# FFN down projection: two more seven-product quads in the second output half, with operand sums overlaid on the activation area and the gain, square and copy steps rescheduled

A Trainium2 kernel in raw Bass, reviewed for correctness before it was run.

## The reference

~~~python
import math
import jax, jax.numpy as jnp
from jax import lax
import numpy as np
D_MODEL = 2048
BATCH = 1
SEQ = 256
DEPTH = 1
N_HEADS = 8
HEAD_DIM = 128
ATTN_DIM = N_HEADS * HEAD_DIM
IDX_HEADS = 16
IDX_DIM = 64
TOPK_MAX = 256
Q_BLOCK = 128
NUM_BUCKETS = 32
MAX_DISTANCE = 128
CONV_CH = 1024
CONV_WIDTH = 31
D_FF = 5632
FFN_RES_WEIGHT = 0.5
EPS = 1e-6
IN_SPLITS = (ATTN_DIM,
             ATTN_DIM,
             ATTN_DIM,
             IDX_HEADS * IDX_DIM,
             IDX_DIM,
             IDX_HEADS,
             2 * CONV_CH,
             2 * D_MODEL)
IN_DIM = int(sum(IN_SPLITS))
IN_OFFSETS = tuple(int(o) for o in np.cumsum(IN_SPLITS)[:-1])
kernel_name = "hybrid_dsa_conformer_gated_macaron"
def rmsnorm(x, g):
    xf = x.astype(jnp.float32)
    y = xf * lax.rsqrt(jnp.mean(xf * xf, axis=-1, keepdims=True) + EPS)
    return (y * g.astype(jnp.float32)).astype(x.dtype)
def layernorm(x, g, b):
    xf = x.astype(jnp.float32)
    mu = jnp.mean(xf, axis=-1, keepdims=True)
    var = jnp.mean(jnp.square(xf - mu), axis=-1, keepdims=True)
    y = (xf - mu) * lax.rsqrt(var + EPS)
    return (y * g.astype(jnp.float32) + b.astype(jnp.float32)).astype(x.dtype)
def swiglu(x, wg, wu, wd):
    return (jax.nn.silu(x @ wg) * (x @ wu)) @ wd
def t5_bucket(dist):
    max_exact = NUM_BUCKETS // 2
    n = jnp.maximum(dist, 0)
    nf = jnp.maximum(n, max_exact).astype(jnp.float32)
    large = max_exact + (jnp.log(nf / max_exact) / math.log(MAX_DISTANCE / max_exact)
                         * (NUM_BUCKETS - max_exact)).astype(jnp.int32)
    large = jnp.minimum(large, NUM_BUCKETS - 1)
    return jnp.where(n < max_exact, n, large)
def dsa_attention(q, k, v, q_idx, k_idx, w_idx, rel_bias):
    B, S = q.shape[0], q.shape[1]
    topk = min(TOPK_MAX, S // 4)
    nb = S // Q_BLOCK
    s_pos = jnp.arange(S, dtype=jnp.int32)
    k_idx_f = k_idx.astype(jnp.float32)
    bias_tab = rel_bias.astype(jnp.float32)
    scale = HEAD_DIM ** -0.5
    def to_blocks(a):
        return jnp.moveaxis(a.reshape((B, nb, Q_BLOCK) + a.shape[2:]), 1, 0)
    def block_fn(args):
        qb, qib, wb, t0 = args
        t_pos = t0 + jnp.arange(Q_BLOCK, dtype=jnp.int32)
        dots = jnp.einsum('bthd,bsd->bths', qib.astype(jnp.float32), k_idx_f) * (IDX_DIM ** -0.5)
        score = jnp.einsum('bths,bth->bts', jax.nn.relu(dots), wb.astype(jnp.float32))
        causal = s_pos[None, :] <= t_pos[:, None]
        score = jnp.where(causal[None], score, -jnp.inf)
        _, sel = lax.top_k(score, topk)
        valid = sel <= t_pos[None, :, None]
        k_sel = jax.vmap(lambda kk, ii: kk[ii])(k, sel)
        v_sel = jax.vmap(lambda vv, ii: vv[ii])(v, sel)
        logits = jnp.einsum('bthd,btkhd->bthk', qb.astype(jnp.float32),
                            k_sel.astype(jnp.float32)) * scale
        bias = bias_tab[t5_bucket(t_pos[None, :, None] - sel)]
        logits = logits + jnp.moveaxis(bias, 3, 2)
        logits = jnp.where(valid[:, :, None, :], logits, -jnp.inf)
        p = jax.nn.softmax(logits, axis=-1)
        out = jnp.einsum('bthk,btkhd->bthd', p, v_sel.astype(jnp.float32))
        return out.astype(v.dtype)
    starts = jnp.arange(nb, dtype=jnp.int32) * Q_BLOCK
    out = lax.map(block_fn, (to_blocks(q), to_blocks(q_idx), to_blocks(w_idx), starts))
    return jnp.moveaxis(out, 0, 1).reshape(B, S, ATTN_DIM)
def conv_module(glu_in, dw, dw_b, ln_g, ln_b, w_pw2):
    a, gate = jnp.split(glu_in, 2, axis=-1)
    h = a * jax.nn.sigmoid(gate)
    h = lax.conv_general_dilated(h, dw[:, None, :].astype(h.dtype), window_strides=(1,),
                                 padding=[(CONV_WIDTH - 1, 0)],
                                 dimension_numbers=('NWC', 'WIO', 'NWC'),
                                 feature_group_count=CONV_CH) + dw_b
    h = jax.nn.silu(layernorm(h, ln_g, ln_b))
    return h @ w_pw2
def setup_inputs(seed: int = 0) -> dict:
    key = jax.random.key(seed)
    ks = iter(jax.random.split(key, 32))
    f32 = jnp.float32
    def w(shape, fan_in):
        return jax.random.normal(next(ks), (DEPTH,) + shape, f32) * fan_in ** -0.5
    def gain(n):
        return 1.0 + 0.05 * jax.random.normal(next(ks), (DEPTH, n), f32)
    def small(n, s=0.02):
        return s * jax.random.normal(next(ks), (DEPTH, n), f32)
    x = jax.random.normal(next(ks), (BATCH, SEQ, D_MODEL), f32)
    rel_bias = 0.5 * jax.random.normal(next(ks), (NUM_BUCKETS, N_HEADS), f32)
    return {
        "x": x,
        "rel_bias": rel_bias,
        "ffn1_pre_g": gain(D_MODEL),
        "ffn1_wg": w((D_MODEL, D_FF), D_MODEL),
        "ffn1_wu": w((D_MODEL, D_FF), D_MODEL),
        "ffn1_wd": w((D_FF, D_MODEL), D_FF),
        "ffn1_post_g": gain(D_MODEL),
        "mix_pre_g": gain(D_MODEL),
        "w_in": w((D_MODEL, IN_DIM), D_MODEL),
        "b_gate": small(2 * D_MODEL, 0.1),
        "w_o": w((ATTN_DIM, D_MODEL), ATTN_DIM),
        "conv_dw": w((CONV_WIDTH, CONV_CH), CONV_WIDTH),
        "conv_dw_b": small(CONV_CH),
        "conv_ln_g": gain(CONV_CH),
        "conv_ln_b": small(CONV_CH),
        "w_pw2": w((CONV_CH, D_MODEL), CONV_CH),
        "w_out": w((D_MODEL, D_MODEL), D_MODEL),
        "mix_post_g": gain(D_MODEL),
        "ffn2_pre_g": gain(D_MODEL),
        "ffn2_wg": w((D_MODEL, D_FF), D_MODEL),
        "ffn2_wu": w((D_MODEL, D_FF), D_MODEL),
        "ffn2_wd": w((D_FF, D_MODEL), D_FF),
        "ffn2_post_g": gain(D_MODEL),
    }
def reference(x, rel_bias, ffn1_pre_g, ffn1_wg, ffn1_wu, ffn1_wd, ffn1_post_g,
              mix_pre_g, w_in, b_gate, w_o, conv_dw, conv_dw_b, conv_ln_g, conv_ln_b,
              w_pw2, w_out, mix_post_g, ffn2_pre_g, ffn2_wg, ffn2_wu, ffn2_wd, ffn2_post_g):
    B, S, _ = x.shape
    h = x
    for l in range(DEPTH):
        f = swiglu(rmsnorm(h, ffn1_pre_g[l]), ffn1_wg[l], ffn1_wu[l], ffn1_wd[l])
        h = h + FFN_RES_WEIGHT * rmsnorm(f, ffn1_post_g[l])
        u = rmsnorm(h, mix_pre_g[l])
        proj = u @ w_in[l]
        q, k, v, qi, ki, wi, glu_in, gates = jnp.split(proj, IN_OFFSETS, axis=-1)
        q = q.reshape(B, S, N_HEADS, HEAD_DIM)
        k = k.reshape(B, S, N_HEADS, HEAD_DIM)
        v = v.reshape(B, S, N_HEADS, HEAD_DIM)
        qi = qi.reshape(B, S, IDX_HEADS, IDX_DIM)
        wi = wi * (IDX_HEADS ** -0.5)
        attn = dsa_attention(q, k, v, qi, ki, wi, rel_bias) @ w_o[l]
        conv = conv_module(glu_in, conv_dw[l], conv_dw_b[l], conv_ln_g[l],
                           conv_ln_b[l], w_pw2[l])
        g_attn, g_conv = jnp.split(jax.nn.sigmoid(gates + b_gate[l]), 2, axis=-1)
        mixed = (g_attn * attn + g_conv * conv) @ w_out[l]
        h = h + rmsnorm(mixed, mix_post_g[l])
        f = swiglu(rmsnorm(h, ffn2_pre_g[l]), ffn2_wg[l], ffn2_wu[l], ffn2_wd[l])
        h = h + FFN_RES_WEIGHT * rmsnorm(f, ffn2_post_g[l])
    return h
_drawn_inputs = setup_inputs
def setup_inputs(seed=0):
    import zlib
    import numpy as np
    out = dict(_drawn_inputs(seed))
    spreads = {}
    factors = {'conv_ln_b': 4.273, 'ffn2_post_g': 3.581}
    for name, (base, spread) in spreads.items():
        noise = np.random.default_rng([zlib.crc32(name.encode()), seed]).standard_normal(out[name].shape)
        drawn = base * np.exp(spread * noise) if base else spread * noise
        out[name] = __import__('jax').numpy.asarray(drawn.astype(out[name].dtype))
    for name, factor in factors.items():
        out[name] = (out[name] * factor).astype(out[name].dtype)
    return out
~~~

## The kernel before

This version passed the check below.

Parts that the change does not touch are left out, as marked.

~~~python
import numpy as np
import concourse.bass as bass
from concourse import mybir
from contextlib import ExitStack
P = 128
D = 2048
SEQ = 256
TT = SEQ // P
KT = D // P
FF = 5632
FT = FF // P
CW = 512
EPS = 1e-6
HEADS, HD = 8, 128
IH, IDIM = 16, 64
CONV = 1024
CT = CONV // P
TAPS = 31
PAD = TAPS - 1
TOPK = 64
BUCKETS = 32
RING = 4
SK = 2
BLK = D // CW
KB = CW // P
NH = 2 * BLK
HW = CW // 2
TILED = 3
WARM = 13
MASKED = -1.0e30
TAKEN = -3.0e30
SPAN = 2 * P + P
RELS = 3 * P - 1
Q_AT, K_AT, V_AT, QI_AT = 0, 1024, 2048, 3072
KI_AT = 4096
GLU_AT = KI_AT + IDIM + IH
GATE_AT = GLU_AT + 2 * CONV
NSMALL = IDIM + IH
UP_CHUNKS = FF // CW
UP_SLABS = 2 * KT // SK
DOWN_SLABS = FT // SK
FFN_LEFT = [2, 2]
FFN_SLABS = UP_CHUNKS * UP_SLABS + BLK * DOWN_SLABS
# ... lines 44 to 48 left out
    plan += [(f"pw{i}", 4, i % 2) for i in range(BLK)]
    for i in range(BLK):
        plan += [(f"ga{i}", 8, 0), (f"wo{i}", 4, 1)]
    plan += [(f"out{i}", 8, i % 2) for i in range(BLK)]
    at, freed, table = FFN_SLABS, list(FFN_LEFT), {}
    for name, slabs, buf in plan:
        table[name] = (at, slabs, buf, None if buf is None else freed[buf])
        at += slabs
        if buf is not None:
            freed[buf] += 1
    return table, at, freed
MIX, MIX_END, MIX_FREED = mix_chunks()
SEVEN = (1, 3, 5)
SUMMED = UP_CHUNKS - 1
DOWN_SEVEN = (9, 11, 13, 15, 17, 19)
PLAIN = [q for q in range(DOWN_SLABS) if q not in DOWN_SEVEN]
FRONT = PLAIN[:1] + [q for two in zip(PLAIN[1:], DOWN_SEVEN) for q in two]
REST = [q for q in PLAIN if q not in FRONT]
HALF_SLABS = 2 * DOWN_SLABS
REST2, REST3 = HALF_SLABS + 2 * len(FRONT), HALF_SLABS + 2 * len(FRONT) + len(REST)
CONVERT = {0: (0,), 1: (1,), 2: (2,), 3: (3, 4), 4: (5,), 5: (6,), 6: (7,), 7: (8,), 8: (9,), 10: (10,)}
SEVENS = len(SEVEN) * SUMMED + 2 * len(DOWN_SEVEN)
ASUMS = len(SEVEN) + len(DOWN_SEVEN)
COMBINES = SUMMED + 2
SCRATCH = 2048
M1, M5, M6, M7 = range(4)
C11, C21, C12, C22 = range(4)
S5, S6, S3, S7 = range(4)
P_SUM, R_SUM, Z_SUM = range(3)
def build(nc, x, rel_bias, f1_wg, f1_wu, f1_wd, f1_post, w_in, b_gate, w_o, conv_dw,
          w_pw2, w_out, mix_post, f2_wg, f2_wu, f2_wd, f2_post,
          bucket_rows, x_tiles, columns, bias_scratch, out):
    f32, f32r = mybir.dt.float32, mybir.dt.float32r
    ALU, ACT, AX = mybir.AluOpType, mybir.ActivationFunctionType, mybir.AxisListType
    ctx = ExitStack()
    with ctx:
        at = [nc.sbuf_base + (-nc.sbuf_base) % 64]
        WORD = 2048
        def sb(name, shape, dt=f32, over=None):
            size = 4 * int(np.prod(shape[1:]))
            size += -size % 32
# ... lines 90 to 108 left out
        wlo, _ = sb("wlo", [P, RING, SK * CW], f32r)
        h_hi, o_h = sb("h_hi", [P, FT, SEQ], f32r)
        h_lo, o_hlo = sb("h_lo", [P, FT, SEQ], f32r)
        h_end = at[0]
        h_f, _ = sb("h_f", [P, FT, SEQ], over=o_hlo)
        gpost, o_gpost = sb("gpost", [P, D])
        at[0] += 4 * CW
        nat, o_nat = sb("nat", [P, TT, CW])
        sg, o_sg = sb("sg", [P, TT, CW])
        junk, _ = sb("junk", [P, D], over=o_nat)
        bgate, o_bgate = sb("bgate", [P, 2, CW])
        assert o_bgate == o_sg + 4 * TT * CW
        comb, _ = sb("comb", [P, 4, CW], over=o_sg)
        down_wsum_lo, _ = sb("down_wsum_lo", [P, 3, CW], f32r, over=o_nat - 4 * CW)
        o_dsum = o_act + 4 * TT * 2 * CW
        down_hi, _ = sb("down_hi", [P, len(DOWN_SEVEN), 4, P], f32r, over=o_dsum)
        o_dlo = o_dsum + 16 * P * len(DOWN_SEVEN)
        down_lo, _ = sb("down_lo", [P, len(DOWN_SEVEN), 4, P], f32r, over=o_dlo)
        down_sum, _ = sb("down_sum", [P, len(DOWN_SEVEN), 4, P], over=o_dlo)
        assert o_dlo + 16 * P * len(DOWN_SEVEN) <= o_act + 8 * KT * SEQ
        small, _ = sb("small", [P, TT, NSMALL])
        dwt, _ = sb("dwt", [P, CT, TAPS])
        assert at[0] <= nc.sbuf_usable_end, at[0]
        x_t, _ = sb("x_t", [P, NH, TT, 2, P], over=h_end - 4 * KT * SEQ)
        at[0] = o_h
        asum_hi, _ = sb("asum_hi", [P, len(SEVEN), 4, P], f32r)
        asum_lo, _ = sb("asum_lo", [P, len(SEVEN), 4, P], f32r)
        asum, _ = sb("asum", [P, len(SEVEN), 4, P])
        afull, _ = sb("afull", [P, len(SEVEN), TT, 2, P])
        wsum_lo, _ = sb("wsum_lo", [P, 3, CW], f32r)
        assert at[0] <= o_hlo, at[0]
# ... lines 140 to 172 left out
        banks = ctx.enter_context(nc.psum_tensor("banks", [P, 8, CW], f32))
# ... lines 174 to 185 left out
        def sem(name):
            return ctx.enter_context(nc.semaphore(name))
# ... lines 188 to 226 left out
        ROOT_OF_PHASE = [1, 2 + TT, 3 + 2 * TT]
# ... lines 228 to 233 left out
        PRE = [0, KT, 2 * KT]
        DWB, LNG, LNB = 3 * KT, 3 * KT + CT, 3 * KT + 2 * CT
        NVEC = 3 * KT + 3 * CT
# ... lines 237 to 239 left out
        LAST = [(FFN_SLABS, 1, BLK - 1), (MIX_END, MIX["out3"][2], BLK - 1), (MIX_END + FFN_SLABS, 1, BLK - 1)]
        LAST_ADDS = [(0, 2), (2, 4), (4, 6), (6, 7), (7, 8)]
        LEFT = [FFN_LEFT, MIX_FREED, [n + m for n, m in zip(MIX_FREED, FFN_LEFT)]]
        def seven_before(f, c, i=0):
            return SEVENS * f + len(SEVEN) * (c - 1) + i
        def down_seven(f, half, i=0):
            return SEVENS * f + len(SEVEN) * SUMMED + len(DOWN_SEVEN) * half + i
        def combined_count(f, c, n):
# ... lines 248 to 262 left out
        def _(sp):
            def load(j, src, slabs_done, kts=SK, width=CW, wait=True):
                if wait:
                    sp.wait_ge(lo_ready, slabs_done)
                sp.dma_start(slot_view(raw, j % RING, kts, width), src).then_inc(raw_full[j % RING], 16)
            XT_BEFORE = {0: (0, 1), 1: (1, 2), 2: (2, 3), 3: (3, 5), 4: (5, 7), 5: (7, 8)}
            X_BEFORE = [9, 10, 11, 12]
# ... lines 270 to 275 left out
            def ffn(f):
                base = ffn_base[f]
                def up(it):
                    for j in range(UP_SLABS):
# ... lines 280 to 285 left out
                        load(j, w[:, k:k + SK, bass.ts(it, CW)], base + UP_SLABS * it + j - RING + 1,
                             wait=not (f == 0 and isinstance(it, int) and j < RING))
                def summed(c, group):
                    for j in range(UP_SLABS):
# ... lines 290 to 296 left out
                for n, (o, q) in enumerate(plan):
                    load(n, rows(w_down[f])[:, q * SK:(q + 1) * SK, o * CW:(o + 1) * CW], down0 + n - RING + 1)
            def chunk(name, w, col, width=CW, kts=SK):
                n0, slabs, _, _ = MIX[name]
                for j in range(slabs):
# ... lines 302 to 400 left out
        def _(act):
            act.dma_start(vec[:, 0:NVEC], columns).then_inc(vec_loaded, 16)
            act.wait_ge(zeros_ready, 2)
            nc.scalar.activation(fsq[:, 0, 0:1], minus_half[:], ACT.Copy)
            def hi(j, done, loads, first=False, kts=SK, width=CW):
                act.wait_ge(raw_full[j % RING], 16 * loads)
                if not first:
                    act.wait_ge(mm_done, done)
                elif j == 0:
                    nc.scalar.activation(whi[:, 0, 0:CW], raw[:, 0, 0:CW], ACT.Copy).then_inc(first_tile, 1)
                    nc.scalar.activation(whi[:, 0, CW:SK * CW], raw[:, 0, CW:SK * CW], ACT.Copy).then_inc(hi_ready, 1)
                    return
                nc.scalar.activation(whi[:, j % RING, 0:kts * width], raw[:, j % RING, 0:kts * width],
                                     ACT.Copy).then_inc(hi_ready, 1)
            def act_hi_half(p, h, a=0, b=TT):
                if p == 0:
# ... lines 417 to 471 left out
            def chunk_squares(done, buf, o, t):
                src, last = acc[:, buf, t, :], (done, buf, o) in LAST
                if last and LAST.index((done, buf, o)) != 1:
                    act.wait_ge(last_added, TT * (LAST.index((done, buf, o)) // 2) + t + 1)
                    src = comb[:, C12 + t, :]
                elif last and t == 0:
                    act.wait_ge(tile0_done, LAST.index((done, buf, o)) + 1)
                else:
                    act.wait_ge(mm_done, done)
# ... lines 481 to 486 left out
            def ffn(f):
                base, p = ffn_base[f], 2 * f
                def up0():
# ... lines 490 to 505 left out
                    for j in range(14 if p == 0 else 12, 16):
                        hi_at(j)
                        if j == 14:
                            for i in range(len(SEVEN)):
                                act.wait_ge(asum_ready, ASUMS * f + i + 1)
                                nc.scalar.activation(asum_hi[:, i], asum[:, i], ACT.Copy).then_inc(asumhi_ready, 1)
                def gate_silu(c):
                    act.wait_ge(combined, combined_count(f, c, 5))
# ... lines 514 to 516 left out
                def hidden_copy(c, group):
                    act.wait_ge(h_psum, UP_CHUNKS * f + c + 1)
                    nc.scalar.activation(h_f[:, bass.ds(KB * c, KB), :], spare_blocks(group), ACT.Copy).then_inc(hf_ready, 1)
                def summed(c, group):
                    first = isinstance(c, int) and c == 1
                    for q in range(UP_SLABS // 2):
                        seven = seven_before(f, c, SEVEN.index(q)) if q in SEVEN else None
                        for j in 2 * q, 2 * q + 1:
                            if q in SEVEN and j % 2:
                                act.wait_ge(wsum_ready, 4 * seven + 3)
                            hi(j, base + UP_SLABS * c + j - RING + 1, base // RING + UP_SLABS // RING * c + j // RING + 1)
                        if q in SEVEN:
                            act.wait_ge(wsum_ready, 4 * seven + 4)
                            if not (first and f == 0 and q == SEVEN[0]):
                                act.wait_ge(wsum_used, seven)
                            nc.scalar.activation(wsum_hi[:], wsum[:], ACT.Copy).then_inc(wsumhi_ready, 1)
                        if q == 1 and not first:
                            gate_silu(c - 1)
                        if q == 6:
                            act.wait_ge(wsum_used, seven_before(f, c, len(SEVEN)))
                            if first:
                                act.wait_ge(acc_free[1], freed0[f][1] + 1)
                            else:
                                act.wait_ge(hidden_ready, SUMMED * f + c - 1)
                            nc.scalar.activation(comb[:, C11, :], banks[:, 4 * (1 - group) + M1, :], ACT.Copy)
                            nc.scalar.activation(comb[:, C22, :], banks[:, 4 * (1 - group) + M5, :],
                                                 ACT.Copy).then_inc(outer_copied, 1)
                    hidden_copy(c - 1, 1 - group)
                up0()
                summed_chunks(act.Fori, summed)
                down0 = base + UP_CHUNKS * UP_SLABS
                def hi_at(n):
                    hi(n, down0 + n - RING + 1, (down0 + n) // RING + 1)
                def quad(half, n, q):
                    if q in DOWN_SEVEN:
                        seven = down_seven(f, half, DOWN_SEVEN.index(q))
                    hi_at(n)
                    if q in DOWN_SEVEN:
                        act.wait_ge(wsum_ready, 4 * seven + 3)
                    hi_at(n + 1)
                    if q in DOWN_SEVEN:
                        act.wait_ge(wsum_ready, 4 * seven + 4)
                        act.wait_ge(wsum_used, seven)
                        nc.scalar.activation(wsum_hi[:], wsum[:], ACT.Copy).then_inc(wsumhi_ready, 1)
                def outer_copies(half):
                    act.wait_ge(wsum_used, down_seven(f, half, len(DOWN_SEVEN)))
                    nc.scalar.activation(comb[:, C11, :], banks[:, 4 * half + M1, :], ACT.Copy)
                    nc.scalar.activation(comb[:, C22, :], banks[:, 4 * half + M5, :], ACT.Copy).then_inc(outer_copied, 1)
                def squares_of(o, first):
                    act.wait_ge(gained, 3 * f + o + 1)
                    for t in range(TT):
                        nc.scalar.activation(comb[:, first + t, :], comb[:, first + t, :], ACT.Square,
                                             accum_out=fsq[:, t, o:o + 1]).then_inc(squared, 1)
                for q in range(DOWN_SLABS):
                    for c in CONVERT.get(q, ()):
                        act.wait_ge(hf_ready, UP_CHUNKS * f + c + 1)
                        nc.scalar.activation(h_hi[:, KB * c:KB * c + KB, :], h_f[:, KB * c:KB * c + KB, :],
                                             ACT.Copy).then_inc(hhi_ready, 1)
                    quad(0, 2 * q, q)
                    if q == 1:
                        gate_silu(SUMMED)
                    if q == 5:
                        hidden_copy(SUMMED, 0)
                    for c in CONVERT.get(q, ()):
                        if 2 * c + 1 in DOWN_SEVEN:
                            i = DOWN_SEVEN.index(2 * c + 1)
                            act.wait_ge(asum_ready, ASUMS * f + len(SEVEN) + i + 1)
                            nc.scalar.activation(down_hi[:, i], down_sum[:, i], ACT.Copy).then_inc(asumhi_ready, 1)
                    if q == DOWN_SEVEN[-1] + 1:
                        outer_copies(0)
                for i, q in enumerate(FRONT):
                    quad(1, HALF_SLABS + 2 * i, q)
                    if i == 4:
                        squares_of(0, C11)
                    if i == 6:
                        squares_of(1, C12)
                for k in range(len(REST)):
                    hi_at(REST2 + k)
                    if k == 1:
                        outer_copies(1)
                for k in range(len(REST)):
                    hi_at(REST3 + k)
                    if k == 3:
                        squares_of(2, C11)
            def hi_in(name, j, kts=SK, width=CW):
                n = MIX[name][0] + j
                hi(j, n - RING + 1, n // RING + 1, kts=kts, width=width)
            def span(name, a, b):
                for j in range(a, b):
                    hi_in(name, j)
            def produced(name):
                n0, slabs, buf, _ = MIX[name]
                act.wait_ge(mm_done, n0 + slabs)
                return buf
# ... lines 611 to 625 left out
            def evict_tr(i, dst, src):
                act.wait_ge(tr_psum, i + 1)
                nc.scalar.activation(dst, src, ACT.Copy).then_inc(tr_evicted, 1)
            def half(i):
                return blocks[:, KB * (i % 2):KB * (i % 2) + KB, :]
            def sigmoid_gate(name, t_out):
# ... lines 632 to 656 left out
            produced("kiwi")
            nc.scalar.activation(small_t[:], kiwi, ACT.Copy).then_inc(kiwi_evicted, 1)
            span("a1", 4, 7)
            act.wait_ge(zeros_ready, 3)
# ... lines 661 to 717 left out
            for j in range(8):
# ... lines 719 to 732 left out
                if j == 7:
                    act.wait_ge(convf_ready, 1)
                    nc.scalar.activation(conv_hi[:], conv_out[:], ACT.Copy).then_inc(convhi_ready, 1)
            for j in range(8):
                hi_in("gc3", j)
# ... lines 738 to 741 left out
            def attend(k):
                if 0 <= k - 2 < HEADS:
                    act.wait_ge(pt_psum, k - 1)
                    if k - 2 >= 2:
                        act.wait_ge(pv_psum, k - 3)
                    nc.scalar.activation(p_t[:, k % 2, :], msc[:, 2, 0:SPAN], ACT.Copy).then_inc(pt_ready, 1)
                if 0 <= k - 3 < HEADS:
                    act.wait_ge(pv_psum, k - 2)
                    nc.scalar.activation(attn_hi[:, k - 3, :], msc[:, 3, SEQ * ((k - 3) % 2):SEQ * ((k - 3) % 2) + SEQ],
                                         ACT.Copy).then_inc(athi_ready, 1)
            def exponentials(k):
                if k < HEADS:
# ... lines 754 to 767 left out
            for i in range(BLK):
# ... lines 769 to 774 left out
                if i == 0:
                    act.wait_ge(pv_psum, HEADS)
                nc.scalar.activation(mix_hi[:, KB * i:KB * i + KB, :], half(i), ACT.Copy).then_inc(mixhi_ready, 1)
            for i in range(1, BLK):
                span(f"out{i}", 0, 4)
# ... lines 780 to 784 left out
        def _(dve):
# ... lines 786 to 917 left out
            def ffn(f):
                base, p = ffn_base[f], 2 * f
                def act_sums(i):
# ... lines 921 to 925 left out
                    link(nc.vector.tensor_tensor(asum[:, i, S6, :], asum[:, i, S5, :], a11, ALU.subtract))
                    nc.vector.tensor_tensor(asum[:, i, S3, :], asum[:, i, S6, :], a12, ALU.add).then_inc(asum_ready, 1)
                def act_sums_lo(i):
                    dve.wait_ge(asumhi_ready, ASUMS * f + i + 1)
                    nc.vector.tensor_tensor(asum_lo[:, i], asum[:, i], asum_hi[:, i], ALU.subtract).then_inc(asumlo_ready, 1)
                def hidden_of_first():
                    dve.wait_ge(mm_done, base + UP_SLABS)
# ... lines 933 to 937 left out
                def hidden(c):
                    dve.wait_ge(silu_ready, SUMMED * f + c)
                    dve.wait_ge(h_psum, UP_CHUNKS * f + c)
                    for t in range(TT):
                        ins = nc.vector.scalar_tensor_tensor(out=nat[:, t, :], in0=comb[:, C12 + t, :], scalar=stat[:, RSTD + t:RSTD + t + 1],
                                                             in1=comb[:, C11 + t, :], op0=ALU.mult, op1=ALU.mult)
                    ins.then_inc(hidden_ready, 1)
                def weight_sums(seven, loads, slot, opens):
                    if not opens:
                        dve.wait_ge(wsumlo_ready, seven)
                    for s in slot, slot + 1:
                        dve.wait_ge(raw_full[s], 16 * loads)
                    b11, b21 = raw[:, slot, 0:CW], raw[:, slot, CW:2 * CW]
                    b12, b22 = raw[:, slot + 1, 0:CW], raw[:, slot + 1, CW:2 * CW]
                    nc.vector.tensor_tensor(wsum[:, P_SUM, :], b11, b12, ALU.add).then_inc(wsum_ready, 1)
                    dve.wait_ge(wsum_ready, 4 * seven + 1)
                    nc.vector.tensor_tensor(wsum[:, R_SUM, :], wsum[:, P_SUM, :], b22, ALU.add).then_inc(wsum_ready, 1)
                    nc.vector.tensor_tensor(b12, b12, b22, ALU.add).then_inc(wsum_ready, 1)
                    dve.wait_ge(wsum_ready, 4 * seven + 2)
                    nc.vector.tensor_tensor(wsum[:, Z_SUM, :], wsum[:, R_SUM, :], b21, ALU.add).then_inc(wsum_ready, 1)
                def weight_sums_lo(seven, low=wsum_lo):
                    dve.wait_ge(wsumhi_ready, seven + 1)
                    nc.vector.tensor_tensor(low[:], wsum[:], wsum_hi[:], ALU.subtract).then_inc(wsumlo_ready, 1)
                def combine(c, group):
                    b = 4 * (1 - group)
                    dve.wait_ge(outer_copied, COMBINES * f + c)
                    nc.vector.tensor_tensor(comb[:, C12, :], comb[:, C11, :], banks[:, b + M6, :], ALU.add).then_inc(combined, 1)
                    dve.wait_ge(combined, combined_count(f, c, 1))
                    nc.vector.tensor_tensor(comb[:, C21, :], comb[:, C12, :], banks[:, b + M7, :], ALU.add).then_inc(combined, 1)
                    dve.wait_ge(combined, combined_count(f, c, 2))
                    nc.vector.tensor_tensor(comb[:, C12, :], comb[:, C22, :], comb[:, C12, :], ALU.subtract).then_inc(combined, 1)
                    dve.wait_ge(combined, combined_count(f, c, 3))
                    nc.vector.tensor_tensor(comb[:, C22, :], comb[:, C22, :], comb[:, C21, :], ALU.subtract).then_inc(combined, 1)
                def combine_last(c, group, done):
                    dve.wait_ge(mm_done, done)
# ... lines 973 to 1004 left out
                down0 = base + UP_CHUNKS * UP_SLABS
                def lo_at(n):
                    lo(n, down0 + n + 1)
                def hidden_sums(c):
                    i, q = DOWN_SEVEN.index(2 * c + 1), 2 * c + 1
                    a11, a12, a21, a22 = (h_f[:, 2 * q + k, t * P:(t + 1) * P] for t in range(TT) for k in range(2))
                    dve.wait_ge(hf_ready, UP_CHUNKS * f + c + 1)
                    link(nc.vector.tensor_tensor(down_sum[:, i, S5, :], a21, a22, ALU.subtract))
                    nc.vector.tensor_tensor(down_sum[:, i, S7, :], a11, a21, ALU.subtract)
                    link(nc.vector.tensor_tensor(down_sum[:, i, S6, :], down_sum[:, i, S5, :], a11, ALU.subtract))
                    nc.vector.tensor_tensor(down_sum[:, i, S3, :], down_sum[:, i, S6, :], a12, ALU.add).then_inc(asum_ready, 1)
                def hidden_sums_lo(c):
                    i = DOWN_SEVEN.index(2 * c + 1)
                    dve.wait_ge(asumhi_ready, ASUMS * f + len(SEVEN) + i + 1)
                    nc.vector.tensor_tensor(down_lo[:, i], down_sum[:, i], down_hi[:, i], ALU.subtract).then_inc(asumlo_ready, 1)
                def hidden_lo(c):
                    dve.wait_ge(hhi_ready, UP_CHUNKS * f + c + 1)
                    if 2 * c + 1 in DOWN_SEVEN:
                        dve.wait_ge(asum_ready, ASUMS * f + len(SEVEN) + DOWN_SEVEN.index(2 * c + 1) + 1)
                    nc.vector.tensor_tensor(h_lo[:, KB * c:KB * c + KB, :], h_f[:, KB * c:KB * c + KB, :],
                                            h_hi[:, KB * c:KB * c + KB, :], ALU.subtract).then_inc(hlo_ready, 1)
                def gain(o, first):
                    if o < 2:
                        dve.wait_ge(combined, combined_count(f, SUMMED + 1, 5))
                    else:
                        dve.wait_ge(acc_free[0], LEFT[2 * f][0])
                    nc.vector.tensor_tensor(fout[:, 2 * o:2 * o + 2].rearrange("p h t n -> p t h n"),
                                            comb[:, first:first + TT, :].rearrange("p t (h n) -> p t h n", n=HW),
                                            gpost[:, o * CW:(o + 1) * CW].rearrange("p (u h n) -> p u h n", u=1, n=HW)
                                            .to_broadcast([P, TT, 2, HW]), ALU.mult).then_inc(gained, 1)
                def quad(half, n, q, between=None):
                    if q in DOWN_SEVEN:
                        seven = down_seven(f, half, DOWN_SEVEN.index(q))
                        weight_sums(seven, (down0 + n) // RING + 1, n % RING, False)
                    if between:
                        between()
                    lo_at(n)
                    lo_at(n + 1)
                    if q in DOWN_SEVEN:
                        weight_sums_lo(seven, down_wsum_lo)
                for q in range(DOWN_SLABS):
                    summed_here = [c for c in CONVERT.get(q, ()) if 2 * c + 1 in DOWN_SEVEN]
                    for c in CONVERT.get(q, ()):
                        if c not in summed_here:
                            hidden_lo(c)
                    for c in summed_here:
                        hidden_sums(c)
                    quad(0, 2 * q, q)
                    for c in summed_here:
                        hidden_sums_lo(c)
                        hidden_lo(c)
                    if q == 1:
                        combine_last(SUMMED, 0, down0)
                    if q == 2:
                        hidden(SUMMED)
                    if q == DOWN_SEVEN[-1] + 1:
                        combine(SUMMED + 1, 1)
                dve.wait_ge(gpost_full, 16 if f == 0 else 48)
                for i, q in enumerate(FRONT):
                    quad(1, HALF_SLABS + 2 * i, q,
                         (lambda: combine_last(SUMMED + 1, 1, down0 + HALF_SLABS)) if i == 2 else None)
                    if i == 3:
                        gain(0, C11)
                    if i == 5:
                        gain(1, C12)
                for k in range(len(REST)):
                    lo_at(REST2 + k)
                    if k == 1:
                        combine(SUMMED + 2, 0)
                for k in range(len(REST)):
                    lo_at(REST3 + k)
                    if k == 1:
                        dve.wait_ge(mm_done, down0 + REST3)
                        dve.wait_ge(combined, combined_count(f, SUMMED + 2, 4))
                        nc.vector.tensor_tensor(comb[:, C11:C11 + TT, :], comb[:, C11:C11 + TT, :], acc[:, 0], ALU.add).then_inc(acc_free[0], 1)
                    if k == 2:
                        gain(2, C11)
            def lo_in(name, j, kts=SK, width=CW):
                lo(j, MIX[name][0] + j + 1, kts, width)
            taps = [0]
            def conv(n):
                for s in range(taps[0], min(taps[0] + n, CT * TAPS)):
                    c, w = s // (2 * TAPS) * 2 + s % 2, s % (2 * TAPS) // 2
                    if s % (2 * TAPS) == 0:
# ... lines 1089 to 1144 left out
            def attend(k):
# ... lines 1146 to 1152 left out
                if 0 <= k - 3 < HEADS:
                    h = k - 3
                    dve.wait_ge(athi_ready, h + 1)
                    nc.vector.tensor_tensor(attn_lo[:, h, :], msc[:, 3, SEQ * (h % 2):SEQ * (h % 2) + SEQ], attn_hi[:, h, :],
                                            ALU.subtract).then_inc(atlo_ready, 1)
                if k < HEADS:
                    lg, s = logit[k % 2], k % 2 * 2
# ... lines 1160 to 1209 left out
            for j in range(8):
                lo_in("gc1", j)
                if j == 1:
                    dve.wait_ge(ln_psum, 1)
                    mu = msc[:, 0:1, 0:SEQ].to_broadcast([P, CT, SEQ])
                    nc.vector.tensor_tensor(conv_out[:], conv_out[:], mu, ALU.subtract).then_inc(ln_centred, 1)
                add_scores(2 + j)
                if j == 3:
# ... lines 1218 to 1239 left out
            for j in range(8):
                lo_in("gc3", j)
                top8(j)
                if j == 0:
                    dve.wait_ge(convhi_ready, 1)
                    nc.vector.tensor_tensor(conv_lo[:], conv_out[:], conv_hi[:], ALU.subtract).then_inc(convlo_ready, 1)
                if j == 4:
                    gate_bias("gc2", 2, gconv[:, 2])
# ... lines 1248 to 1263 left out
            for i in range(BLK):
# ... lines 1265 to 1268 left out
                for j in range(8):
# ... lines 1270 to 1278 left out
                    if j == 7:
                        dve.wait_ge(mixhi_ready, i + 1)
                        nc.vector.tensor_tensor(mix_lo[:, KB * i:KB * i + KB, :], blocks[:, KB * (i % 2):KB * (i % 2) + KB, :],
                                                mix_hi[:, KB * i:KB * i + KB, :], ALU.subtract).then_inc(mixlo_ready, 1)
            dve.wait_ge(gpost_full, 32)
            for i in range(1, BLK):
# ... lines 1285 to 1298 left out
        def _(pe):
            def mm(o, a, b, **kw):
                return nc.tensor.matmul(o, a, b, **kw)
            def slab_tile(t, j, ready, buf, hi_, lo_, first, last, kts=SK, width=CW):
                pe.wait_ge(lo_ready, ready)
                vh, vl = slot_view(whi, j % RING, kts, width), slot_view(wlo, j % RING, kts, width)
# ... lines 1305 to 1310 left out
                return ins
            def slab(j, ready, buf, hi_, lo_, first, last, kts=SK, width=CW, opening=False):
                vh, vl = slot_view(whi, j % RING, kts, width), slot_view(wlo, j % RING, kts, width)
                for k in range(kts):
# ... lines 1315 to 1374 left out
            def ffn(f):
                base, p = ffn_base[f], 2 * f
                def up0():
                    def args_of(j):
                        return j, base + j + 1, j // 8, act_hi, act_lo, (j % 8) * SK, KT - 1
                    for m in range(2):
# ... lines 1381 to 1385 left out
                        for j in range(8, 16):
                            slab(*args_of(j))
                def seven_products(seven, ready, g, group, opens, closes, acts, sums, low):
                    u, b = g + 1, 1 - group
                    a11, a12, a22 = acts
# ... lines 1391 to 1405 left out
                    low_pass(m1, a11, b11, closes)
                    low_pass(m2, a12, b21).then_inc(mm_done, 1)
                    pe.wait_ge(hi_ready, ready + 1)
                    high(m3, a3, b22)
# ... lines 1410 to 1412 left out
                    low_pass(m7, a7, b12q, closes).then_inc(mm_done, 1)
                    pe.wait_ge(wsumhi_ready, seven + 1)
                    high(m5, a5, bp, opens)
                    high(m6, a6, br, opens)
                    high(m4, a22, bz)
                    pe.wait_ge(wsumlo_ready, seven + 1)
                    low_pass(m5, a5, bp, closes)
                    low_pass(m6, a6, br, closes)
                    low_pass(m4, a22, bz).then_inc(wsum_used, 1)
                def summed(c, group):
                    first = isinstance(c, int) and c == 1
# ... lines 1424 to 1426 left out
                    for q in range(UP_SLABS // 2):
                        if q in SEVEN:
                            i = SEVEN.index(q)
                            if i == 0 and first:
                                for m in range(2):
                                    pe.wait_ge(acc_free[m], freed0[f][m] + 1)
                                pe.wait_ge(asumlo_ready, ASUMS * f + len(SEVEN))
                            elif i == 0:
                                pe.wait_ge(combined, combined_count(f, c - 1, 5))
# ... lines 1436 to 1441 left out
                        if q == 6:
                            pe.wait_ge(combined, combined_count(f, c, 2))
                            hidden_transpose(c - 1, 1 - group, first)
                def hidden_transpose(c, group, first=False):
                    if first:
                        pe.wait_ge(acc_free[1], freed0[f][1] + 1)
                    else:
                        pe.wait_ge(hidden_ready, SUMMED * f + c)
                    transposed(nat[:], 0, KB, dst=spare_blocks(group)).then_inc(h_psum, 1)
                up0()
                summed_chunks(pe.Fori, summed)
                down0 = base + UP_CHUNKS * UP_SLABS
                def down_slab(n, q, buf):
                    slab(n, down0 + n + 1, buf, h_hi, h_lo, q * SK, FT - 1)
                def quad(half, n, q):
                    if q in DOWN_SEVEN:
                        i = DOWN_SEVEN.index(q)
                        acts = [[k_tile(t, 2 * q + k, m) for t in (h_hi, h_lo)] for m, k in ((0, 0), (0, 1), (1, 1))]
                        pe.wait_ge(asumlo_ready, ASUMS * f + len(SEVEN) + i + 1)
                        seven_products(down_seven(f, half, i), down0 + n + 1, n % RING, 1 - half, i == 0,
                                       i == len(DOWN_SEVEN) - 1, acts, [down_hi[:, i], down_lo[:, i]], down_wsum_lo)
                    else:
                        for o in range(2):
                            down_slab(n + o, q, 2 * (1 - half) + o)
                pe.wait_ge(hf_ready, UP_CHUNKS * f + SUMMED)
                for q in range(DOWN_SLABS):
                    if q % 2 == 0:
                        pe.wait_ge(hlo_ready, UP_CHUNKS * f + q // 2 + 1)
                    if q == DOWN_SEVEN[0]:
                        pe.wait_ge(hf_ready, UP_CHUNKS * (f + 1))
                    quad(0, 2 * q, q)
                    if q == 3:
                        hidden_transpose(SUMMED, 0)
                pe.wait_ge(combined, combined_count(f, SUMMED + 1, 2))
                for i, q in enumerate(FRONT):
                    if i == 2:
                        pe.wait_ge(combined, combined_count(f, SUMMED + 1, 5))
                    quad(1, HALF_SLABS + 2 * i, q)
                for k, q in enumerate(REST):
# ... lines 1481 to 1486 left out
                last_slabs(p + 1, args_of)
            def slabs(name, a, b, hi_=act_hi, lo_=act_lo, kts=SK, width=CW):
                n0, count, buf, freed = MIX[name]
                if a == 0:
# ... lines 1491 to 1641 left out
_INS = ["x", "rel_bias", "ffn1_wg", "ffn1_wu", "ffn1_wd", "ffn1_post_g", "w_in",
        "b_gate", "w_o", "conv_dw", "w_pw2", "w_out", "mix_post_g",
        "ffn2_wg", "ffn2_wu", "ffn2_wd", "ffn2_post_g"]
_COLUMNS = ["ffn1_pre_g", "mix_pre_g", "ffn2_pre_g", "conv_dw_b", "conv_ln_g", "conv_ln_b"]
# ... lines 1646 to 1656 left out
def kernel(**inputs):
# ... lines 1658 to 1661 left out
    for name in _INS:
        a = np.ascontiguousarray(inputs[name])
        arrays[f"in_{name}_dram"] = a
        ap = nc.dram_tensor(f"in_{name}_dram", a.shape, mybir.dt.from_np(a.dtype), kind="ExternalInput").ap()
        args.append(ap if name == "rel_bias" else ap[0])
    arrays["in_bucket_rows_dram"] = bucket_rows()
    args.append(nc.dram_tensor("in_bucket_rows_dram", (BUCKETS, RELS), mybir.dt.float32, kind="ExternalInput").ap())
    for name, a in ("x_tiles", x_tiles(np.asarray(inputs["x"]))), ("columns", columns(inputs)):
        arrays[f"in_{name}_dram"] = a
        args.append(nc.dram_tensor(f"in_{name}_dram", a.shape, mybir.dt.float32, kind="ExternalInput").ap())
    args.append(nc.dram_tensor("bias_scratch", (HEADS, RELS), mybir.dt.float32).ap())
    o = nc.dram_tensor("out_0_dram", (1, SEQ, D), mybir.dt.float32, kind="ExternalOutput").ap()
# ... lines 1674 to 1677 left out
~~~

## The change

The change computes more of the down projection with seven block products instead of eight. Quads 5 and 7 join the existing six, but only for the second pair of output chunks. Their left-operand sums are rebuilt from `h_hi + h_lo` at the end of the first half and split into hi and lo parts. They are held in the first 8 KiB of the activation area, which is idle until `fout` is written there. The gains and squares of outputs 0 and 1 therefore move behind the last seven-product quad, next to the copies that start the final combine.

~~~diff
--- before.py
+++ after.py
@@ -60,16 +60,18 @@
 MIX, MIX_END, MIX_FREED = mix_chunks()
 SEVEN = (1, 3, 5)
 SUMMED = UP_CHUNKS - 1
 DOWN_SEVEN = (9, 11, 13, 15, 17, 19)
-PLAIN = [q for q in range(DOWN_SLABS) if q not in DOWN_SEVEN]
-FRONT = PLAIN[:1] + [q for two in zip(PLAIN[1:], DOWN_SEVEN) for q in two]
+EXTRA = (5, 7)
+SEVEN_OF = (DOWN_SEVEN, DOWN_SEVEN + EXTRA)
+PLAIN = [q for q in range(DOWN_SLABS) if q not in SEVEN_OF[1]]
+FRONT = PLAIN[:1] + [q for two in zip(PLAIN[1:], SEVEN_OF[1]) for q in two]
 REST = [q for q in PLAIN if q not in FRONT]
 HALF_SLABS = 2 * DOWN_SLABS
 REST2, REST3 = HALF_SLABS + 2 * len(FRONT), HALF_SLABS + 2 * len(FRONT) + len(REST)
 CONVERT = {0: (0,), 1: (1,), 2: (2,), 3: (3, 4), 4: (5,), 5: (6,), 6: (7,), 7: (8,), 8: (9,), 10: (10,)}
-SEVENS = len(SEVEN) * SUMMED + 2 * len(DOWN_SEVEN)
-ASUMS = len(SEVEN) + len(DOWN_SEVEN)
+SEVENS = len(SEVEN) * SUMMED + len(SEVEN_OF[0]) + len(SEVEN_OF[1])
+ASUMS = len(SEVEN) + len(SEVEN_OF[1])
 COMBINES = SUMMED + 2
 SCRATCH = 2048
 M1, M5, M6, M7 = range(4)
 C11, C21, C12, C22 = range(4)
@@ -120,8 +122,13 @@
         assert o_bgate == o_sg + 4 * TT * CW
         comb, _ = sb("comb", [P, 4, CW], over=o_sg)
         down_wsum_lo, _ = sb("down_wsum_lo", [P, 3, CW], f32r, over=o_nat - 4 * CW)
         o_dsum = o_act + 4 * TT * 2 * CW
+        extra_hi, o_ehi = sb("extra_hi", [P, len(EXTRA), 4, P], f32r, over=o_act)
+        extra_lo, o_elo = sb("extra_lo", [P, len(EXTRA), 4, P], f32r, over=o_act + 16 * P * len(EXTRA))
+        extra_full, _ = sb("extra_full", [P, len(EXTRA), SK, SEQ], over=o_ehi)
+        extra_sum, _ = sb("extra_sum", [P, len(EXTRA), 4, P], over=o_elo)
+        assert o_elo + 16 * P * len(EXTRA) <= o_dsum
         down_hi, _ = sb("down_hi", [P, len(DOWN_SEVEN), 4, P], f32r, over=o_dsum)
         o_dlo = o_dsum + 16 * P * len(DOWN_SEVEN)
         down_lo, _ = sb("down_lo", [P, len(DOWN_SEVEN), 4, P], f32r, over=o_dlo)
         down_sum, _ = sb("down_sum", [P, len(DOWN_SEVEN), 4, P], over=o_dlo)
@@ -547,20 +554,20 @@
                 down0 = base + UP_CHUNKS * UP_SLABS
                 def hi_at(n):
                     hi(n, down0 + n - RING + 1, (down0 + n) // RING + 1)
                 def quad(half, n, q):
-                    if q in DOWN_SEVEN:
-                        seven = down_seven(f, half, DOWN_SEVEN.index(q))
+                    if q in SEVEN_OF[half]:
+                        seven = down_seven(f, half, SEVEN_OF[half].index(q))
                     hi_at(n)
-                    if q in DOWN_SEVEN:
+                    if q in SEVEN_OF[half]:
                         act.wait_ge(wsum_ready, 4 * seven + 3)
                     hi_at(n + 1)
-                    if q in DOWN_SEVEN:
+                    if q in SEVEN_OF[half]:
                         act.wait_ge(wsum_ready, 4 * seven + 4)
                         act.wait_ge(wsum_used, seven)
                         nc.scalar.activation(wsum_hi[:], wsum[:], ACT.Copy).then_inc(wsumhi_ready, 1)
                 def outer_copies(half):
-                    act.wait_ge(wsum_used, down_seven(f, half, len(DOWN_SEVEN)))
+                    act.wait_ge(wsum_used, down_seven(f, half, len(SEVEN_OF[half])))
                     nc.scalar.activation(comb[:, C11, :], banks[:, 4 * half + M1, :], ACT.Copy)
                     nc.scalar.activation(comb[:, C22, :], banks[:, 4 * half + M5, :], ACT.Copy).then_inc(outer_copied, 1)
                 def squares_of(o, first):
                     act.wait_ge(gained, 3 * f + o + 1)
@@ -583,17 +590,19 @@
                             act.wait_ge(asum_ready, ASUMS * f + len(SEVEN) + i + 1)
                             nc.scalar.activation(down_hi[:, i], down_sum[:, i], ACT.Copy).then_inc(asumhi_ready, 1)
                     if q == DOWN_SEVEN[-1] + 1:
                         outer_copies(0)
+                    if q >= DOWN_SLABS - len(EXTRA):
+                        i = q - DOWN_SLABS + len(EXTRA)
+                        act.wait_ge(asum_ready, ASUMS * f + len(SEVEN) + len(DOWN_SEVEN) + i + 1)
+                        nc.scalar.activation(extra_hi[:, i], extra_sum[:, i], ACT.Copy).then_inc(asumhi_ready, 1)
                 for i, q in enumerate(FRONT):
                     quad(1, HALF_SLABS + 2 * i, q)
-                    if i == 4:
-                        squares_of(0, C11)
-                    if i == 6:
-                        squares_of(1, C12)
                 for k in range(len(REST)):
                     hi_at(REST2 + k)
-                    if k == 1:
+                    if k == 2:
+                        squares_of(0, C11)
+                        squares_of(1, C12)
                         outer_copies(1)
                 for k in range(len(REST)):
                     hi_at(REST3 + k)
                     if k == 3:
@@ -1016,8 +1025,20 @@
                 def hidden_sums_lo(c):
                     i = DOWN_SEVEN.index(2 * c + 1)
                     dve.wait_ge(asumhi_ready, ASUMS * f + len(SEVEN) + i + 1)
                     nc.vector.tensor_tensor(down_lo[:, i], down_sum[:, i], down_hi[:, i], ALU.subtract).then_inc(asumlo_ready, 1)
+                def extra_sums(i):
+                    q = EXTRA[i]
+                    link(nc.vector.tensor_tensor(extra_full[:, i], h_hi[:, SK * q:SK * q + SK, :], h_lo[:, SK * q:SK * q + SK, :],
+                                                 ALU.add))
+                    a11, a12, a21, a22 = (extra_full[:, i, k, t * P:(t + 1) * P] for t in range(TT) for k in range(2))
+                    link(nc.vector.tensor_tensor(extra_sum[:, i, S5, :], a21, a22, ALU.subtract))
+                    nc.vector.tensor_tensor(extra_sum[:, i, S7, :], a11, a21, ALU.subtract)
+                    link(nc.vector.tensor_tensor(extra_sum[:, i, S6, :], extra_sum[:, i, S5, :], a11, ALU.subtract))
+                    nc.vector.tensor_tensor(extra_sum[:, i, S3, :], extra_sum[:, i, S6, :], a12, ALU.add).then_inc(asum_ready, 1)
+                def extra_sums_lo(i):
+                    dve.wait_ge(asumhi_ready, ASUMS * f + len(SEVEN) + len(DOWN_SEVEN) + i + 1)
+                    nc.vector.tensor_tensor(extra_lo[:, i], extra_sum[:, i], extra_hi[:, i], ALU.subtract).then_inc(asumlo_ready, 1)
                 def hidden_lo(c):
                     dve.wait_ge(hhi_ready, UP_CHUNKS * f + c + 1)
                     if 2 * c + 1 in DOWN_SEVEN:
                         dve.wait_ge(asum_ready, ASUMS * f + len(SEVEN) + DOWN_SEVEN.index(2 * c + 1) + 1)
@@ -1032,16 +1053,16 @@
                                             comb[:, first:first + TT, :].rearrange("p t (h n) -> p t h n", n=HW),
                                             gpost[:, o * CW:(o + 1) * CW].rearrange("p (u h n) -> p u h n", u=1, n=HW)
                                             .to_broadcast([P, TT, 2, HW]), ALU.mult).then_inc(gained, 1)
                 def quad(half, n, q, between=None):
-                    if q in DOWN_SEVEN:
-                        seven = down_seven(f, half, DOWN_SEVEN.index(q))
+                    if q in SEVEN_OF[half]:
+                        seven = down_seven(f, half, SEVEN_OF[half].index(q))
                         weight_sums(seven, (down0 + n) // RING + 1, n % RING, False)
                     if between:
                         between()
                     lo_at(n)
                     lo_at(n + 1)
-                    if q in DOWN_SEVEN:
+                    if q in SEVEN_OF[half]:
                         weight_sums_lo(seven, down_wsum_lo)
                 for q in range(DOWN_SLABS):
                     summed_here = [c for c in CONVERT.get(q, ()) if 2 * c + 1 in DOWN_SEVEN]
                     for c in CONVERT.get(q, ()):
@@ -1058,19 +1079,23 @@
                     if q == 2:
                         hidden(SUMMED)
                     if q == DOWN_SEVEN[-1] + 1:
                         combine(SUMMED + 1, 1)
+                    if q >= DOWN_SLABS - len(EXTRA):
+                        extra_sums(q - DOWN_SLABS + len(EXTRA))
                 dve.wait_ge(gpost_full, 16 if f == 0 else 48)
                 for i, q in enumerate(FRONT):
                     quad(1, HALF_SLABS + 2 * i, q,
                          (lambda: combine_last(SUMMED + 1, 1, down0 + HALF_SLABS)) if i == 2 else None)
-                    if i == 3:
-                        gain(0, C11)
-                    if i == 5:
-                        gain(1, C12)
+                    if i < len(EXTRA):
+                        extra_sums_lo(i)
                 for k in range(len(REST)):
                     lo_at(REST2 + k)
                     if k == 1:
+                        dve.wait_ge(wsum_used, down_seven(f, 1, len(SEVEN_OF[1])))
+                        gain(0, C11)
+                        gain(1, C12)
+                    if k == 3:
                         combine(SUMMED + 2, 0)
                 for k in range(len(REST)):
                     lo_at(REST3 + k)
                     if k == 1:
@@ -1453,14 +1478,18 @@
                 down0 = base + UP_CHUNKS * UP_SLABS
                 def down_slab(n, q, buf):
                     slab(n, down0 + n + 1, buf, h_hi, h_lo, q * SK, FT - 1)
                 def quad(half, n, q):
-                    if q in DOWN_SEVEN:
-                        i = DOWN_SEVEN.index(q)
+                    if q in SEVEN_OF[half]:
+                        i = SEVEN_OF[half].index(q)
                         acts = [[k_tile(t, 2 * q + k, m) for t in (h_hi, h_lo)] for m, k in ((0, 0), (0, 1), (1, 1))]
+                        if q in EXTRA:
+                            sums = [t[:, EXTRA.index(q)] for t in (extra_hi, extra_lo)]
+                        else:
+                            sums = [t[:, i] for t in (down_hi, down_lo)]
                         pe.wait_ge(asumlo_ready, ASUMS * f + len(SEVEN) + i + 1)
                         seven_products(down_seven(f, half, i), down0 + n + 1, n % RING, 1 - half, i == 0,
-                                       i == len(DOWN_SEVEN) - 1, acts, [down_hi[:, i], down_lo[:, i]], down_wsum_lo)
+                                       i == len(SEVEN_OF[half]) - 1, acts, sums, down_wsum_lo)
                     else:
                         for o in range(2):
                             down_slab(n + o, q, 2 * (1 - half) + o)
                 pe.wait_ge(hf_ready, UP_CHUNKS * f + SUMMED)
~~~

## The check

The check is the build for the chip, then a run in the instruction-level simulator with its race detector on. The run must end, and the outputs must be finite and agree with the reference within bounds. The ways it can end:

A. it passes
B. a data race: two accesses to the same memory (SBUF, PSUM or DRAM) that nothing orders, a PSUM bank conflict among them
C. a semaphore race: a wait that different increments can meet, or an increment or clear that is not ordered with a wait and can change what the wait sees
D. deadlock or hang: instructions wait on each other for ever, whether the build finds the cycle, the simulator stops, or the run times out
E. NaN or inf turns up in an output or on the way
F. wrong values: finite, but they differ from the reference by more than the check allows
G. a read of memory that was never written or still holds another tile's data, or an access out of bounds
H. the build refuses the kernel: no space, an operand or instruction that the hardware rules do not allow, or a check of the builder such as low-precision accumulation
I. the chip stops the program with an error

## The review, before the run

**Schedule constants.** `PLAIN` now has 14 entries. `FRONT` is 0,1,9,2,11,3,13,4,15,6,17,8,19,10,5,12,7 (17 entries), and `REST` is 14,16,18,20,21. So REST2 = 44+34 = 78, REST3 = 83 and the end is 88 = 4·22. Quad 0 is still first and quad 21 last. The first seven-product quad is still index 2, where PE waits for `combined_count(f, SUMMED + 1, 5)`. Five `REST` slabs cover every visible `k ==` branch. The tail in `last_slabs` is not shown.

**Counts.** SEVENS = 30+6+8 = 44, and `down_seven` offsets half 1 by 6, which matches `SEVEN_OF[0]`. ASUMS = 11. `asum_ready`, `asumhi_ready` and `asumlo_ready` each rise 3+6+2 times per FFN, in index order. PE's `len(SEVEN) + i + 1` with i = 6,7 matches `extra_sums_lo`. A seven-product quad raises `mm_done` twice, as two plain slabs do. The `closes` index follows `SEVEN_OF[half]`.

**Overlay.** `extra_hi` and `extra_lo` take 4096 bytes each and end exactly at `o_dsum`. Each index of `extra_full` and `extra_hi` has the same 2048 bytes. ACT overwrites `extra_full` only after `asum_ready`, and `extra_lo` is produced elementwise in place like `down_lo`. The size of that gap suggests `fout` for o = 0,1 lives there. `gain(0)` and `gain(1)` now follow `dve.wait_ge(wsum_used, down_seven(f, 1, len(SEVEN_OF[1])))`, which covers PE's last read.

**Operands.** `extra_sums` reads `h_hi` and `h_lo`. Their writes reach DVE through `hhi_ready`, and through `hlo_ready` → PE → `mm_done` → ACT → `hi_ready`. The order a11, a12, a21, a22 equals that of `hidden_sums`. `link` covers the read-after-write steps.

**Deadlock.**
- At q = 20, ACT does `outer_copies(0)` before waiting for the extra sum. DVE combines and then sums.
- In REST2, DVE waits for `wsum_used` after `lo_at(79)`, and PE's last seven-product quad needs nothing later from DVE.
- ACT does `hi_at(80)`, then waits for `gained`. DVE's combine at k = 3 waits for `outer_copied`.
- In REST3, `gain(2)` follows `lo_at(85)` and ACT squares after `hi_at(86)`.

No cycle was found.

**Least trusted place: `comb` on ACT.** At REST2 k == 2 the order is `squares_of(0, C11)`, `squares_of(1, C12)`, `outer_copies(1)`. The squares write in place to `comb[:, first + t, :]`, so they write slots 0,1,2,3. `outer_copies` then writes slot C11 = 0 and slot C22 = 3. Its only wait is `act.wait_ge(wsum_used, ...)`, which PE raises and which says nothing about the squares. The squares raise `squared`, but ACT does not wait for it here. The `gained` waits order DVE's reads, not ACT's own earlier writes.

Before the change, the squares ran after front quads 4 and 6. Later `hi_at` calls then closed a loop through DVE, PE and `mm_done` before the copies. That loop is now gone: only ACT program order separates the writes, and one instruction separates the last square on slot 3 from the copy into it.

On ACT and DVE the kernel does not rely on program order elsewhere:
- ACT waits for its own `hf_ready` before converting `h_f`.
- DVE waits for its own `wsumlo_ready` before rewriting `wsum`.
- `combine` waits for count 2 and then count 3, where the dependence on the step just before is only a write after a read.

A detector that demands a semaphore between conflicting accesses on one engine reports this pair. One that accepts in-order writes lets it pass. A wait on `squared` before the copies would close it.

**PSUM.** Half 1 keeps its M products in banks 4–7 and its plain sums in banks 0–3. The outer copies read banks 4–7 after the last seven-product quad, while PE writes banks 0–3.

**Numerics.** Two more quads in one half, with sums from a hi/lo pair that nearly restores fp32, add little error.

Chances: A 0.37, B 0.50, C 0.02, D 0.04, E 0.01, F 0.03, G 0.01, H 0.01, I 0.01.

Forecast: B

## The result

The version failed with a data race.

~~~text
RaceCondition: Single-core race (core 0)
WRITE(comb_72) without proper synchronization with prior op WRITE(comb_72) which is Activation instruction #400, but this WRITE is only synchronized with Activation instructions through #398.
Prior Instruction I-2553 : ACT Activation wait:S[gained]>=1 out=[dt.float32@comb_72_set:[[2048, 128], [1, 512]], dt.float32@fsq_52_set:[[8, 128], [1, 1]]] in=[dt.float32@comb_72_set:[[2048, 128], [1, 512]], 0, 1, 0] func=ActivationFunctionType.Square  update:S[squared]++1
Current Instruction I-2559 : ACT Activation wait:S[wsum_used]>=44 out=[dt.float32@comb_72_set:[[2048, 128], [1, 512]]] in=[dt.float32@banks_set+2048:[[4096, 128], [1, 512]], 0, 1, 0] func=ActivationFunctionType.Copy 
~~~

## The repair

A later version passed the same check. Against the failing version:

~~~diff
--- before.py
+++ after.py
@@ -596,18 +596,19 @@
                         act.wait_ge(asum_ready, ASUMS * f + len(SEVEN) + len(DOWN_SEVEN) + i + 1)
                         nc.scalar.activation(extra_hi[:, i], extra_sum[:, i], ACT.Copy).then_inc(asumhi_ready, 1)
                 for i, q in enumerate(FRONT):
                     quad(1, HALF_SLABS + 2 * i, q)
                 for k in range(len(REST)):
                     hi_at(REST2 + k)
                     if k == 2:
                         squares_of(0, C11)
                         squares_of(1, C12)
+                        act.wait_ge(squared, 2 * TT * BLK * f + 2 * TT)
                         outer_copies(1)
                 for k in range(len(REST)):
                     hi_at(REST3 + k)
                     if k == 3:
                         squares_of(2, C11)
             def hi_in(name, j, kts=SK, width=CW):
                 n = MIX[name][0] + j
                 hi(j, n - RING + 1, n // RING + 1, kts=kts, width=width)
             def span(name, a, b):
~~~

## Why

**The fault.** In the second output half of the down projection, ACT now runs this at `REST2`, `k == 2`:

`squares_of(0, C11)`
`squares_of(1, C12)`
`outer_copies(1)`

The squares work in place: `nc.scalar.activation(comb[:, first + t, :], comb[:, first + t, :], ACT.Square, ...)`. With `C11, C21, C12, C22 = range(4)` and `TT` = 2 they write `comb` slots 0, 1, 2 and 3. `outer_copies(1)` then writes slot C11 = 0 and slot C22 = 3. Its only wait is `act.wait_ge(wsum_used, down_seven(f, half, len(SEVEN_OF[half])))`, and PE raises `wsum_used` for weight sums.

**Reading the message.**
- The prior op waits for `gained` >= 1. `3 * f + o + 1` gives 1 only for f = 0, o = 0. Its output has no offset in `comb` or `fsq`, so it is the t = 0 square on slot 0.
- The current op waits for `wsum_used` >= 44. `down_seven(0, 1, 8)` is 10·3 + 6 + 8 = 44. It reads `banks` from element 2048 = 4·`CW`, which is bank 4 = `4 * half + M1` for half = 1. It is the copy into slot 0.

So the pair is a square and a later copy on ACT, both writing slot 0, in the first FFN.

**Why the synchronisation stops at #398.** The words "through #398" suggest that here the checker carried the order on ACT only as far as some semaphore chain reached. `gain(0, C11)` comes after DVE's `lo_at(REST2 + 1)`, so `gained` most likely vouches for ACT's `hi_at(79)`. After that come `hi_at(80)` and the first square. If only the activations are numbered, these are #398, #399 and #400. The body of `lo` is left out, so this reading is an inference.

**Why the earlier version passed.** There the squares followed front quads 4 and 6, and the last seven-product quad was front quad 12. ACT's conversions for quads 7 to 12 came after the squares in ACT order, and PE needed those conversions before its last `wsum_used`. The wait in `outer_copies(1)` therefore covered the squares. In the failing version every front quad comes before the squares, so that `wsum_used` value is reached without them. The wait kept its form but lost that cover.

**The repair.** One line is added between the squares and the copies:

`act.wait_ge(squared, 2 * TT * BLK * f + 2 * TT)`

Each of the four squares raises `squared` by one. The target is 4 for f = 0 and 16 + 4 = 20 for f = 1. The 16 fits two earlier phases of `TT * BLK` = 8 each. Waiting for all four covers slot 0 (first square) and slot 3 (fourth square). The squares stand earlier in ACT's own stream, so the wait adds no cycle. It holds the copies until the squares have completed, so it cures the missing order and is not only a silencer. The repair diff has no other line. The overlay, `extra_sums`, the index tables and the PE changes stand unaltered in the version that passed.

**Not settled.** Only one report is printed, so it does not show whether the slot 3 pair would also have been reported. Some increments of `squared` are left out. That the base `2 * TT * BLK * f` is right rests on the passing run.

## On a chip

Harm on a chip is not shown: the PSUM page says ScalarE's queue is strict FIFO, and three squares stand between the two writes of slot 0. The ScalarE page says back-to-back activations overlap by about 93 ns, so the pair on slot 3, with one copy between its two writes, is the closer one. No page measures two overlapping ScalarE writes to the same bytes.

## The review in hindsight

The forecast was right, and the place it trusted least was the place that failed. The deciding step was to list the slots written by the squares (0 to 3) and by the copies (0 and 3), and then ask what the copies wait for: "The squares raise `squared`, but ACT does not wait for it here." It also saw why the old schedule was safe ("That loop is now gone"), and the wait it suggested is the one the repair adds.

One flaw is emphasis. It stressed the closer pair on slot 3, with one instruction between, while the tool reported slot 0, where three squares lie between; distance in program order gave no protection.

The other is that it left the checker's rule open, with A at 0.37. The code it cited, such as ACT waiting for its own `hf_ready` and `combine` waiting between steps for a write after a read, already pointed to a rule that wants a semaphore even within one engine.

## What to carry to other kernels

When an instruction moves later in one engine's stream, recheck every wait that used to cover it through other engines. A semaphore target can keep its form and still stop implying that instruction, because the work that carried the order now comes first. This checker reported two ScalarE writes to the same bytes with no semaphore chain between them, even with other instructions in between. For in-place work, list the slots written before and after the move, and check that some wait covers each of them.
